# A change to a kernel

A Trainium2 kernel in Tile. Each change is traced through the code before it is run; then its result is given, and at the end why.

## The inputs

From the reference program:

~~~python
D_MODEL = 1024
BATCH = 1
SEQ = 512
DEPTH = 1
MEM_LEN = 256
EPS = 1e-6
MIX_WIDTH = D_MODEL
ML_WIDTH = MIX_WIDTH // 2
DA_WIDTH = MIX_WIDTH - ML_WIDTH
ML_HEADS = 4
ML_HEAD_DIM = ML_WIDTH // ML_HEADS
ML_CHUNK = 64
CONV_WIDTH = 4
DA_HEADS = 4
DA_VDIM = DA_WIDTH // DA_HEADS
DA_QK_DIM = DA_VDIM // 2
Q_BLOCK = 128
CA_HEADS = 4
CA_HEAD_DIM = D_MODEL // CA_HEADS
PEER_HEADS = 8
PEER_KEYS = 128
PEER_EXPERTS = PEER_KEYS * PEER_KEYS
PEER_TOPK = 16
PEER_DKEY = 128
PEER_HALF = PEER_DKEY // 2
PEER_BLOCK = 128
IN_SPLITS = (2 * ML_WIDTH,
             ML_WIDTH,
             ML_WIDTH,
             ML_HEADS,
             ML_HEADS,
             2 * DA_HEADS * DA_QK_DIM,
             2 * DA_HEADS * DA_QK_DIM,
             DA_WIDTH)
IN_WIDTH = sum(IN_SPLITS)
SPLIT_IDX = tuple(int(c) for c in np.cumsum(IN_SPLITS)[:-1])
kernel_name = "hymba_mlstm_diffattn_peer_layer"
~~~

The reference program's inputs, by name, type and shape:

~~~text
x: float32 [1, 512, 1024]
mem: float32 [1, 256, 1024]
norm_mix_g: float32 [1, 1024]
w_in: float32 [1, 1024, 3592]
conv_w: float32 [1, 4, 1024]
b_igate: float32 [1, 4]
b_fgate: float32 [1, 4]
ml_norm_g: float32 [1, 512]
lambda_q1: float32 [1, 64]
lambda_k1: float32 [1, 64]
lambda_q2: float32 [1, 64]
lambda_k2: float32 [1, 64]
da_norm_g: float32 [1, 512]
w_out: float32 [1, 1024, 1024]
norm_ca_g: float32 [1, 1024]
norm_mem_g: float32 [1, 1024]
w_cq: float32 [1, 1024, 1024]
w_ck: float32 [1, 1024, 1024]
w_cv: float32 [1, 1024, 1024]
w_co: float32 [1, 1024, 1024]
norm_ffn_g: float32 [1, 1024]
w_pq: float32 [1, 1024, 1024]
sub_keys: float32 [1, 8, 2, 128, 64]
peer_u: float32 [1, 16384, 1024]
peer_v: float32 [1, 16384, 1024]
final_norm_g: float32 [1024]
~~~

## The kernel

This version passes the check below. Parts that the changes do not touch are left out, as marked.

~~~python
from contextlib import ExitStack
import concourse.bass as bass
import concourse.tile as tile
from concourse import mybir
from concourse.masks import make_identity
from concourse._compat import with_exitstack
F32 = mybir.dt.float32
I32 = mybir.dt.int32
U32 = mybir.dt.uint32
F32R = mybir.dt.float32r
BF16 = mybir.dt.bfloat16
AF = mybir.ActivationFunctionType
OP = mybir.AluOpType
AX = mybir.AxisListType
PSUM = bass.MemoryType.PSUM
DRAM = bass.MemoryType.DRAM
P = 128
S = 512
D = 1024
ND = 8
MEM = 256
NB = S // P
EPS = 1e-6
NEG = -1.0e30
SLOPES = [2.0 ** (-2.0 * (h + 1)) for h in range(4)]
HEADS = 8
TOPK = 16
SLOTS = HEADS * TOPK
LAM_INIT = 0.2
NDENSE = 2
TD = NDENSE * P
U0A, U1A = (1,), ()
PACE = {"proj": 0.9, "ml": .8, "da": 1, "ca": 1.2, "route": 4, "W": .4, "dense": 2.1}
WJ = (("pool",), ("pool",))
WI = (("act", "dve", "abs", "dve"), ("act", "dve", "abs", "dve"))
LOW = ("pool",) * 8 + ('pool', 'dve', 'dve', 'dve', 'pool', 'dve', 'dve', 'dve')
LOW_FIRST = ('dve', 'dve', 'dve', 'dve', 'dve', 'dve', 'dve', 'dve')
PE_END = 111
def skewed(items, *stages, after=None):
    held = {}
    for i in range(len(items) + len(stages) - 1):
        for k, st in enumerate(stages):
            j = i - k
            if 0 <= j < len(items):
                held[j] = st(items[j], held.get(j))
                if k == len(stages) - 1:
                    del held[j]
        if after:
            after()
def at(t, *i):
    return tuple(x[i] for x in t) if isinstance(t, tuple) else t[i]
class Features:
    def __init__(self, parts):
        self.parts = parts
        self.per = ND // len(parts)
        self.split = isinstance(parts[0], tuple)
    def __call__(self, k, sl=slice(None)):
        return at(self.parts[k // self.per], slice(None), k % self.per, sl)
    def span(self, k, n, sl=slice(None)):
        k0 = k % self.per
        return at(self.parts[k // self.per], slice(None), slice(k0, k0 + n), sl)
def row_bcast(ap, n):
    return bass.AP(tensor=ap.tensor, offset=ap.offset, ap=[[0, P], [1, n]])
@with_exitstack
def layer_kernel(ctx, tc, x, mem, norm_mix_g, w_in, conv_w, b_igate, b_fgate, ml_norm_g,
                 lambda_q1, lambda_k1, lambda_q2, lambda_k2, da_norm_g, w_out, norm_ca_g,
                 norm_mem_g, w_cq, w_ck, w_cv, w_co, norm_ffn_g, w_pq, sub_keys, peer_u, peer_v,
                 final_norm_g, out):
    nc = tc.nc
    xf = x[0]
    w_in, w_out, w_cq, w_ck, w_cv, w_co, w_pq = (a[0] for a in (w_in, w_out, w_cq, w_ck, w_cv, w_co, w_pq))
    uf = peer_u[0]
    vf = peer_v[0]
    outf = out[0]
    const = ctx.enter_context(tc.tile_pool(name="const", bufs=1))
    keep = ctx.enter_context(tc.tile_pool(name="keep", bufs=1))
    dram = ctx.enter_context(tc.tile_pool(name="dram", bufs=1, space=DRAM))
    pctx = [ExitStack()]
    ctx.callback(lambda: pctx[0].close())
    def open_psum(name, **n):
        pctx[0].close()
        pool = pctx[0].enter_context(tc.tile_pool(name=name, bufs=1, space=PSUM))
        return [lambda nm, tag=tag, k=k: pool.tile([P, 512], F32, tag=tag, name=nm, bufs=k) for tag, k in n.items()]
    psums = open_psum("psumf", ps=3, pa=3, pb=2)
    def ps(name):
        return psums[0](name)
    def pa(name):
        return psums[1](name)
    def pb(name):
        return psums[2](name)
    ident = const.tile([P, P], F32, name="ident")
    make_identity(nc, ident)
    iota_n = const.tile([P, P], F32, name="iota_n")
    nc.gpsimd.iota(iota_n, pattern=[[1, P]], base=0, channel_multiplier=0,
                   allow_small_or_imprecise_dtypes=True)
    nhalf = const.tile([P, 4], F32, name="nhalf")
    nc.gpsimd.memset(nhalf, -0.5)
    iota_mk = const.tile([P, TOPK, TOPK], BF16, name="iota_mk")
    nc.vector.tensor_copy(iota_mk, iota_n[:, :TOPK].unsqueeze(2).to_broadcast([P, TOPK, TOPK]))
    zero_col = const.tile([P, 1], F32, name="zero_col")
    nc.gpsimd.memset(zero_col, 0.0)
    one_col = const.tile([P, 1], F32, name="one_col")
    nc.gpsimd.memset(one_col, 1.0)
    x2_d = dram.tile([S, D], F32, name="x2_d")
    h3_d = [dram.tile([P, D], F32, name=f"h3_d{i}") for i in range(NB)]
    def rstd_of(pool, ss, n, width, name, after=1.0, on_pool=False):
        r = pool.tile([P, n], F32, tag=f"rstd{n}", name=name, bufs=4)
# ... lines 108 to 113 left out
        v = pool.tile([P, n], F32, tag=f"rstv{n}", name=name + "v", bufs=2)
        t = pool.tile([P, n], F32, tag=f"rstt{n}", name=name + "t", bufs=2)
# ... lines 116 to 119 left out
        for _ in range(3):
# ... lines 121 to 127 left out
    bp = bctx.enter_context(tc.tile_pool(name="base", bufs=1))
    mp = fctx.enter_context(tc.tile_pool(name="mixers", bufs=1, side="right"))
    actx = ExitStack()
    home = [actx.enter_context(tc.tile_pool(name="first", bufs=1, side="right"))]
    rings = {"big": 4, "wr": 5, "wH": 2, "wL": 2}
    def ft(shape, tag, name, bufs=2, dt=F32):
        return home[0].tile(shape, dt, tag=tag, name=name, bufs=bufs)
    def mt(shape, tag, name, bufs=2, dt=F32):
        return mp.tile(shape, dt, tag=tag, name=name, bufs=bufs)
    def big(shape, name, dt=F32):
        return ft(shape, "big", name, bufs=rings["big"], dt=dt)
    group = [0]
    def whole(alloc):
        return lambda n, name: Features([alloc([P, ND, n], name)])
    def pair(n, name):
        if group[0]:
            return Features([tuple(big([P, ND, n], name + hl, F32R) for hl in "HL")])
        if n > P:
            return Features([big([P, ND, n], name)])
        return Features([u_tile(name, [P, ND, n])])
    def halves(n, name):
        if group[0]:
            return pair(n, name)
        per = min(ND, ND * P // n)
        return Features([tuple(u_tile(f"{name}{hl}{i}", [P, per, n], F32R) for hl in "HL") for i in range(ND // per)])
    def put(dst, src):
        if isinstance(dst, tuple):
            nc.scalar.copy(dst[0], src)
            nc.vector.tensor_sub(dst[1], src, dst[0].bitcast(F32))
        else:
            nc.scalar.copy(dst, src)
    def w2(name):
        return mt([P, 512], "w2", name, bufs=5)
    def w4(shape, name, dt=F32):
        return (home[0] if "w4" in rings else bp).tile(shape, dt, tag="w4", name=name, bufs=rings.get("w4", 3))
    def w_tile(shape, name):
        return ft(shape, "w", name, bufs=rings["w"])
    def w_chunk(src, c0, name):
        t = w_tile([P, ND, 256], name)
        nc.sync.dma_start(t, src[:, c0:c0 + 256].rearrange("(k p) c -> p k c", p=P))
        return t
    def load_x(src, T0, NT, name):
        t = big([P, NT, D], name)
        nc.sync.dma_start(t, src[T0 * P:(T0 + NT) * P, :].rearrange("(t p) d -> p t d", p=P))
        return t
    x_first = load_x(xf, 0, 1, "x0")
    rows = mp.tile([64, P], F32, name="rows")
# ... lines 175 to 180 left out
    cols = bp.tile([P, 64], F32, name="cols")
    nc.vector.tensor_copy(cols, cps[:, :64])
    wg = mp.tile([P, ND, 8], F32, name="wg")
    nc.sync.dma_start(wg, w_in[:, 2048:2056].rearrange("(k p) c -> p k c", p=P))
    wgs = tuple(mp.tile([P, ND, 8], F32R, name=f"wg{hl}") for hl in "HL")
    put(wgs, wg)
    def setup_small():
        g_ml = mp.tile([P, 512], F32, name="g_ml")
        nc.sync.dma_start(g_ml, row_bcast(ml_norm_g, 512))
        g_da = mp.tile([P, 512], F32, name="g_da")
        nc.sync.dma_start(g_da, row_bcast(da_norm_g, 512))
        g_ffn = bp.tile([P, D], F32, name="g_ffn")
# ... lines 193 to 196 left out
        lsum = mp.tile([P, 2], F32, name="lsum")
# ... lines 198 to 202 left out
        nlam = mp.tile([P, 1], F32, name="nlam")
# ... lines 204 to 208 left out
        skT = bp.tile([P, HEADS, P], F32, name="skT")
# ... lines 210 to 215 left out
    bi = mp.tile([4, 1], F32, name="bi")
    nc.sync.dma_start(bi, b_igate.rearrange("o h -> h o"))
    bf = mp.tile([4, 1], F32, name="bf")
    nc.sync.dma_start(bf, b_fgate.rearrange("o h -> h o"))
    caus = mp.tile([P, P], F32, name="caus")
# ... lines 221 to 229 left out
    for h in range(4):
        nb.append(mp.tile([P, S], F32, name=f"nb{h}"))
        nc.gpsimd.tensor_scalar(nb[h], dist, -SLOPES[h], None, op0=OP.mult)
    kT = mp.tile([P, 4, S], F32, name="kT")
    v1 = mp.tile([P, 4, 4, 132], F32, name="v1")
    nc.gpsimd.memset(v1[:, :, :, 128:132], 1.0)
    dakT = mp.tile([P, 4, S], F32, name="dakT")
    dav = mp.tile([P, 4, 512], F32, name="dav")
    zc = mp.tile([P, ND, 3], F32, name="zc")
    nc.gpsimd.memset(zc, 0.0)
    e_all = mp.tile([4, S], F32, name="e_all")
    Osc = mp.tile([4, 4], F32, name="Osc")
    nc.gpsimd.memset(Osc, 0.0)
    Qs = mp.tile([4, 5], F32, name="Qs")
    nc.gpsimd.memset(Qs, 0.0)
    EO = mp.tile([P, P], F32, name="EO")
    nc.gpsimd.memset(EO, 0.0)
    mk_d = dram.tile([P, ND, MEM], F32, name="mk_d")
    mv_d = dram.tile([P, 2, D], F32, name="mv_d")
    def three(o, l, r, start, stop):
        nc.tensor.matmul(o, lhsT=l[0], rhs=r[0], start=start, stop=False)
        nc.tensor.matmul(o, lhsT=l[0], rhs=r[1], start=False, stop=False)
        nc.tensor.matmul(o, lhsT=l[1], rhs=r[0], start=False, stop=stop)
    def product(o, l, r, start, stop):
        if isinstance(l, tuple):
            three(o, l, r, start, stop)
        else:
            nc.tensor.matmul(o, lhsT=l, rhs=r, start=start, stop=stop)
    lows = [0]
    def low(dst, src, high):
        kind = LOW[min(lows[0], len(LOW) - 8 + lows[0] % 8)] if group[0] else LOW_FIRST[lows[0] % 8]
        lows[0] += 1
        e = nc.gpsimd if kind == "pool" else nc.vector
        e.tensor_sub(dst, src, high.bitcast(F32))
    def w_parts(src, c0, name, split):
        for q in range(2):
            sh = [P, 4, 256]
            raw = ft(sh, "wr", f"{name}_{q}", bufs=rings["wr"])
            nc.sync.dma_start(raw, src[q * 512:(q + 1) * 512, c0:c0 + 256].rearrange("(k p) c -> p k c", p=P))
            if not split:
                yield range(4 * q, 4 * q + 4), raw
                continue
            if group[0] or rings["wH"] and lows[0] % 2:
                H = ft(sh, "wH", f"{name}H{q}", bufs=rings["wH"], dt=F32R)
            else:
                H = keep.tile(sh, F32R, tag="hv", name=f"{name}H{q}", bufs=2)
            L = ft(sh, "wL", f"{name}L{q}", bufs=rings["wL"], dt=F32R)
            nc.scalar.copy(H, raw)
            low(L, raw, H)
            yield range(4 * q, 4 * q + 4), (H, L)
    def sumsq(src, junk, name):
        ss = ft([P, 1], "ss", name, bufs=4)
        nc.scalar.activation(junk, src, AF.Square, accum_out=ss)
        return ss
    def to_features(src_tiles, gcol, name, alloc, gain_on_act=False):
        T = alloc(len(src_tiles) * P, name)
        for tt, st in enumerate(src_tiles):
            for q in range(2):
                tp = ps(f"{name}p{tt}{q}")
                for k in range(4):
                    kk = 4 * q + k
                    nc.tensor.transpose(tp[:, k * P:(k + 1) * P], st[:, kk * P:(kk + 1) * P], ident)
                tsl = slice(tt * P, (tt + 1) * P)
                dst = T.span(4 * q, 4, tsl)
                tpv = tp.rearrange("p (k t) -> p k t", k=4)
                if gcol is None:
                    put(dst, tpv)
                elif isinstance(dst, tuple) or gain_on_act:
                    for k in range(4):
                        col = gcol + 4 * q + k
                        g = cols[:, col:col + 1]
                        d = at(dst, slice(None), k)
                        h = d[0] if isinstance(d, tuple) else d
                        nc.scalar.activation(h, tpv[:, k, :], AF.Copy, scale=g)
# ... lines 304 to 309 left out
    def normed(tiles, gcol, name, on_pool, alloc):
        xs = []
        for tt, t in enumerate(tiles):
            o = w4([P, D], f"{name}x{tt}")
            r = rstd_of(home[0], sumsq(t, o, f"{name}s{tt}"), 1, D, f"{name}r{tt}", on_pool=on_pool)
            nc.vector.tensor_scalar(o, t, r[:, 0:1], None, op0=OP.mult)
            xs.append(o)
        return to_features(xs, gcol, name, alloc, gain_on_act=not on_pool)
    def proj_feat(src, c0, nf, T, n, name, evac, parts=w_parts):
        for c in range(nf // 2):
            o = [pa(f"{name}o{c}{j}") for j in range(2)]
            for ks, w in parts(src, c0 + c * 256, f"{name}w{c}", T.split):
                for j in range(2):
                    for k in ks:
                        product(o[j][:, :n], at(w, slice(None), k - ks[0], slice(j * P, (j + 1) * P)), T(k),
                                k == 0, k == ND - 1)
                    if ks[-1] == ND - 1:
                        evac(2 * c + j, o[j][:, :n])
            feed("proj", n // P)
    def proj_tok(src, c0, n, T, NT, name, evac, parts=w_parts):
        for c in range(0, n, 256):
            o = [pa(f"{name}o{c}_{tt}") for tt in range(NT)]
            for ks, w in parts(src, c0 + c, f"{name}w{c}", T.split):
                for tt in range(NT):
                    for k in ks:
                        product(o[tt][:, :256], T(k, slice(tt * P, (tt + 1) * P)), at(w, slice(None), k - ks[0]),
                                k == 0, k == ND - 1)
                    if ks[-1] == ND - 1:
                        evac(tt, c, o[tt][:, :256])
            feed("proj", NT)
    feeder, owed = [], [0.0]
    def feed(where, n=1):
        owed[0] += n * PACE[where]
        while owed[0] >= 1 and feeder:
            if next(feeder[0], None) is None:
                feeder.pop(0)
            else:
                owed[0] -= 1
    def mem_front():
        ms = [u_tile(f"mem{tt}") for tt in range(2)]
        for tt in range(2):
            nc.sync.dma_start(ms[tt], mem[0, tt * P:(tt + 1) * P, :])
        mT = normed(ms, 16, "mT", True, halves)
        mkT = big([P, ND, MEM], "mkT")
        def ev_k(f, o):
            nc.scalar.copy(mkT[:, f, :], o)
        proj_feat(w_ck, 0, ND, mT, MEM, "mk", ev_k)
        nc.sync.dma_start(mk_d, mkT)
        mv = big([P, 2, D], "mv")
        def ev_v(tt, c, o):
            nc.scalar.copy(mv[:, tt, c:c + 256], o)
        proj_tok(w_cv, 0, D, mT, 2, "mv", ev_v)
        nc.sync.dma_start(mv_d, mv)
    small, convs = [], [None]
    def queued_behind(ins, first):
        if first is not None:
            tc.add_manual_dep(ins.ins, first.ins.name,
                              mybir.DependencyInfo(mybir.DependencyClass.NoSync, mybir.DependencyReason.DATA))
    def mixers(T0, NT, hT):
        G = NT * P
        g = f"g{T0}_"
        gl = slice(T0 * P, T0 * P + G)
        gs = mt([P, 3, 8], "gs", f"gs{g}")
        for tt in range(NT):
            gp = ps(f"gp{g}{tt}")
            for k in range(ND):
                product(gp[:, :8], hT(k, slice(tt * P, (tt + 1) * P)), at(wgs if group[0] else wg, slice(None), k), k == 0, k == ND - 1)
            nc.scalar.copy(gs[:, tt, :], gp[:, :8])
        def row(name):
            return mt([4, G], "row", f"{name}{g}", bufs=6)
        ig, z, az, u, den = row("ig"), row("z"), row("az"), row("u"), row("dn")
        for dst, bias, w in ((ig, bi, 0), (z, bf, 1)):
            gr = ps(f"gr{g}{w}")
            for tt in range(NT):
                nc.tensor.transpose(gr[:4, tt * P:(tt + 1) * P], gs[:, tt, 4 * w:4 * w + 4], ident)
            nc.vector.tensor_scalar(dst, gr[:4, :G], bias[:, 0:1], None, op0=OP.add)
        nc.vector.scalar_tensor_tensor(az, z, -1.0, z, op0=OP.mult, op1=OP.max)
# ... lines 387 to 401 left out
        for tt in range(NT):
            T = T0 + tt
            sl = slice(tt * P, (tt + 1) * P)
            last = slice(tt * P + P - 1, tt * P + P)
            eb = e_all[:, T * P:(T + 1) * P]
            nc.vector.tensor_tensor_scan(c_[:, sl], one_col[:4].to_broadcast([4, P]), lf[:, sl], 0.0, op0=OP.mult, op1=OP.add)
# ... lines 408 to 412 left out
            for b in range(T + 1):
                nc.vector.tensor_scalar(EO[32 * b:32 * b + 4, :], e_all[:, b * P:(b + 1) * P],
                                        Osc[:, b:b + 1], None, op0=OP.add)
            ep = ps(f"ep{T}")
            nc.tensor.transpose(ep[:, :P], EO, ident)
            et = mt([P, P], "eo", f"eo{T}", bufs=3)
# ... lines 419 to 422 left out
        tp = ps(f"thp{g}")
        for tt in range(NT):
# ... lines 425 to 447 left out
        def ev_v(tt, c, o):
            h = c // P
            nc.scalar.copy(v1[:, T0 + tt, h:h + 2, 0:P], o.rearrange("p (h e) -> p h e", h=2))
# ... lines 451 to 455 left out
        def ev_o(tt, c, o):
            nc.scalar.activation(gsig[tt][:, c:c + 256], o, AF.Sigmoid)
            nc.vector.tensor_mul(gsig[tt][:, c:c + 256], gsig[tt][:, c:c + 256], g_ml[:, c:c + 256])
        proj_tok(w_in, 1536, 512, hT, NT, f"o{g}", ev_o)
        def ev_da(f, o):
            if f < 4:
                nc.scalar.mul(daqT[:, f, :], o, -0.125)
            else:
                nc.scalar.copy(dakT[:, f - 4, gl], o)
        proj_feat(w_in, 2056, 8, hT, G, f"da{g}", ev_da)
        def ev_dv(tt, c, o):
            nc.scalar.copy(dav[:, T0 + tt, c:c + 256], o)
# ... lines 468 to 514 left out
        for tt in range(NT):
# ... lines 516 to 521 left out
        def scores(it, _):
            tt, h = it
            T = T0 + tt
            L = (T + 1) * P
# ... lines 526 to 538 left out
        def combined(it, got):
            tt, h = it
            T = T0 + tt
            L = (T + 1) * P
# ... lines 543 to 555 left out
        def attended(it, got):
            tt, h = it
            T = T0 + tt
# ... lines 559 to 571 left out
        for tt in range(NT):
# ... lines 573 to 581 left out
        for tt in range(NT):
            nc.sync.dma_start(xs[tt], xf[(T0 + tt) * P:(T0 + tt + 1) * P, :])
        def ev_x(tt, c, o):
            nc.vector.tensor_add(xs[tt][:, c:c + 256], xs[tt][:, c:c + 256], o)
        proj_tok(w_out, 0, D, mixT, NT, f"wo{g}", ev_x)
        return xs
    def tail(blocks, xs, on_pool, one, turn):
        G = len(blocks) * P
        g = f"t{blocks[0]}_"
        g_ffn = small[2]
        chunks = {}
        def resident(src, c0, name, split=False):
            if name not in chunks:
                chunks[name] = w_chunk(src, c0, name)
            return [(range(ND), chunks[name])]
# ... lines 597 to 602 left out
        def ev_q(f, o):
            nc.scalar.mul(qc[:, f, :], o, 0.0625)
# ... lines 605 to 610 left out
        def attend(j, _):
            T = blocks[j]
# ... lines 613 to 627 left out
            def c_turned(h, pe):
                tp = ps(f"ct{T}{h}")
                for k in range(2):
                    nc.tensor.transpose(tp[:, k * P:(k + 1) * P], pe[:, k * P:(k + 1) * P], ident)
                pT = ft([P, 2, P], "ac", f"pT{T}{h}", bufs=2)
                nc.scalar.copy(pT, tp[:, :MEM].rearrange("p (k t) -> p k t", k=2))
                return pT
            def c_attended(h, pT):
                o = pb(f"co{T}{h}")
                for k in range(2):
                    for m_ in range(2):
                        nc.tensor.matmul(o[:, k * P:(k + 1) * P],
                                         lhsT=mv[:, m_, (2 * h + k) * P:(2 * h + k + 1) * P],
                                         rhs=pT[:, m_, :], start=m_ == 0, stop=m_ == 1)
                put(oT.span(2 * h, 2), o[:, :MEM].rearrange("p (k t) -> p k t", k=2))
# ... lines 643 to 646 left out
            def ev_c(_, c, o):
                nc.vector.tensor_add(xt[:, c:c + 256], xt[:, c:c + 256], o)
# ... lines 649 to 659 left out
        def asked(j, fT):
            T = blocks[j]
            pq = one([P, HEADS, P], f"pq{T}")
            def ev_p(f, o):
                nc.scalar.copy(pq[:, f, :], o)
            proj_feat(w_pq, 0, ND, fT, P, f"pq{g}" if group[0] else f"pq{T}", ev_p, parts)
            turn(T, pq)
        skewed(range(len(blocks)), attend, mixed, asked)
    def key_scores(T, pq, tile_):
        skT = small[4]
        scs = []
        for q in range(2):
            sc = tile_([P, 8, P], f"sc{T}{q}")
            sp2 = [ps(f"rs{T}{q}{c}") for c in range(2)]
            for w in range(4):
                for c in range(2):
                    h = 4 * q + w
                    nc.tensor.matmul(sp2[c][:, w * P:(w + 1) * P],
                                     lhsT=pq[64 * c:64 * c + 64, h, :],
                                     rhs=skT[64 * c:64 * c + 64, h, :], start=True, stop=True)
            for c in range(2):
                nc.scalar.copy(sc[:, 4 * c:4 * c + 4, :], sp2[c].rearrange("p (a n) -> p a n", a=4))
            scs.append(sc)
        return scs
    def route(T, scs, dense, tile_):
        gate = ft([P, SLOTS], "gate", f"gate{T}", bufs=1) if dense else keep.tile([P, SLOTS], F32, tag="gate", name=f"gate{T}", bufs=2)
        eidx = None if dense else keep.tile([P, SLOTS], I32, tag="eidx", name=f"eidx{T}", bufs=2)
        If = ft([P, SLOTS], "If", f"If{T}", bufs=1)
        Jf = ft([P, SLOTS], "Jf", f"Jf{T}", bufs=1)
        for q in range(2):
            sc = scs[q]
            tv = ft([P, 8, TOPK], "tv", f"tv{T}{q}", bufs=1)
            ti = ft([P, 8, TOPK], "ti", f"ti{T}{q}", bufs=1, dt=U32)
            for hc in range(8):
                a = sc[:, hc, :]
# ... lines 695 to 702 left out
            tvv = tv.rearrange("p (c h) k -> p h c k", c=2)
            for r0, r1, n in ((0, 4, 16), (4, 16, 4)):
                at = 0 if r0 == 0 else 64
                dst = cand[:, :, at:at + (r1 - r0) * n].rearrange("p h (a b) -> p h a b", b=n)
                sh = [P, 4, r1 - r0, n]
                nc.vector.tensor_tensor(dst, tvv[:, :, 0, r0:r1].unsqueeze(3).to_broadcast(sh),
                                        tvv[:, :, 1, :n].unsqueeze(2).to_broadcast(sh), op=OP.add)
            bv = ft([P, 4, TOPK], "bv", f"bv{T}{q}", bufs=1)
            bj = ft([P, 4, TOPK], "bj", f"bj{T}{q}", bufs=1, dt=U32)
            for h in range(4):
                a = cand[:, h, :]
# ... lines 714 to 717 left out
                nc.vector.max_index(bj[:, h, 8:], bv[:, h, 8:], a)
            ab = ft([P, 4, 64], "ab", f"ab{T}{q}", bufs=1, dt=U32)
            abf = ft([P, 4, 64], "abf", f"abf{T}{q}", bufs=1)
            rc = ft([P, 2, 64], "rc", f"rc{T}{q}", bufs=1, dt=BF16)
            bjf = bj.rearrange("p h k -> p (h k)")
            for r, (op, v) in enumerate(((OP.logical_shift_right, 4), (OP.logical_shift_right, 2),
                                         (OP.bitwise_and, 15), (OP.bitwise_and, 3))):
                nc.vector.tensor_scalar(ab[:, r, :], bjf, v, None, op0=op)
# ... lines 726 to 729 left out
            nc.vector.tensor_add(rc[:, 1, :], abf[:, 2, :], abf[:, 3, :])
            sl = slice(64 * q, 64 * q + 64)
            eq = tile_([P, 8, 256], f"eq{T}{q}", BF16)
            tb = tile_([P, 8, 256], f"tb{T}{q}", BF16)
            nc.scalar.copy(tb.rearrange("p c (m k) -> p c m k", k=TOPK), tf.unsqueeze(3).to_broadcast([P, 8, TOPK, TOPK]))
            for c in range(2):
                nc.vector.tensor_tensor(eq[:, 4 * c:4 * c + 4, :].rearrange("p h (m k) -> p h m k", k=TOPK),
# ... lines 737 to 742 left out
            for c, dst in ((0, If), (1, Jf)):
                e = eq[:, 4 * c:4 * c + 4, :]
                nc.vector.tensor_add(dst[:, sl].rearrange("p (h k) -> p h k", h=4), e[:, :, :16], e[:, :, 16:32])
            if not dense:
                nc.vector.scalar_tensor_tensor(eidx[:, sl], If[:, sl], float(P), Jf[:, sl], op0=OP.mult, op1=OP.add)
            gt = gate[:, sl].rearrange("p (h k) -> p h k", h=4)
            nc.vector.tensor_tensor(gt, bv, bv[:, :, 0:1].to_broadcast([P, 4, TOPK]), op=OP.subtract)
# ... lines 750 to 753 left out
            nc.vector.tensor_tensor(gt, gt, gsum.unsqueeze(2).to_broadcast([P, 4, TOPK]), op=OP.mult)
            feed("route")
        if not dense:
            return eidx, gate
        tr = ft([P, 3, P], "tr", f"tr{T}")
        tp = ps(f"trp{T}")
        for i, t in enumerate((If, Jf, gate)):
            nc.tensor.transpose(tp[:, i * P:(i + 1) * P], t, ident)
        nc.scalar.copy(tr, tp[:, :3 * P].rearrange("p (a t) -> p a t", a=3))
        return tr
    def u_tile(name, shape=(P, D), dt=F32):
        return keep.tile(list(shape), dt, tag="u", name=name, bufs=4)
    def gather(src, eidx, s, name):
        u = u_tile(name)
        g = nc.gpsimd.indirect_dma_start(out=u, out_offset=None, in_=src,
                                         in_offset=bass.IndirectOffsetOnAxis(ap=eidx[:, s:s + 1], axis=0))
        if in_step[0] or on_pe[0]:
            tc.keep_in_program_order(g)
        return u
    def finish(blocks, ys):
        dma = nc.gpsimd if blocks[0] < NB - NDENSE else nc.sync
        x2s = []
        for T in blocks:
            x2s.append(u_tile(f"x2_{T}"))
            dma.dma_start(x2s[-1], x2_d[T * P:(T + 1) * P, :])
        gf = u_tile(f"gf{blocks[0]}")
        dma.dma_start(gf, row_bcast(final_norm_g, D))
        rs = []
        for T, x2, y in zip(blocks, x2s, ys):
            if isinstance(y, list):
                for n in range(2):
                    sl = slice(n * 512, (n + 1) * 512)
                    nc.vector.tensor_add(x2[:, sl], x2[:, sl], y[n])
                y = keep.tile([P, D], F32, tag="hv", name=f"yj{T}", bufs=2)
            else:
                nc.vector.tensor_add(x2, x2, y)
            ss = keep.tile([P, 1], F32, tag="yss", name=f"yss{T}", bufs=2)
            nc.scalar.activation(y, x2, AF.Square, accum_out=ss)
            rs.append(rstd_of(keep, ss, 1, D, f"yr{T}", on_pool=True))
        for T, x2, r in zip(blocks, x2s, rs):
            for n in range(2):
                sl = slice(n * 512, (n + 1) * 512)
                nc.vector.scalar_tensor_tensor(x2[:, sl], x2[:, sl], r[:, 0:1], gf[:, sl], op0=OP.mult, op1=OP.mult)
                nc.sync.dma_start(outf[T * P:(T + 1) * P, sl], x2[:, sl])
    in_step = [False]
    coefs, on_pe, lane = {}, [False], [None]
    def sparse_dots(T, eidx, gate, aside):
        h3 = keep.tile([P, D], F32, tag="hv", name=f"h3k{T}", bufs=2)
        nc.sync.dma_start(h3, h3_d[T])
        act = keep.tile([P, SLOTS], F32, tag="act", name=f"act{T}", bufs=1)
        for s in range(SLOTS):
            u = gather(uf, eidx, s, f"u{T}_{s}")
            if s % 8 in aside:
                nc.gpsimd.tensor_tensor(u, u, h3, op=OP.mult)
                nc.scalar.activation(u, u, AF.Copy, accum_out=act[:, s:s + 1])
            else:
                nc.vector.scalar_tensor_tensor(u, u, 1.0, h3, op0=OP.mult, op1=OP.mult,
                                               accum_out=act[:, s:s + 1])
            yield s
        nc.scalar.activation(act, act, AF.Gelu)
        nc.vector.tensor_mul(gate, act, gate)
        coefs[T] = gate
    def sparse_sums(T, eidx):
        act = coefs[T]
        acc = keep.tile([P, D], F32, tag="hv", name=f"vacc{T}", bufs=2)
        pe, last = None, None
        for s in range(SLOTS):
            v = gather(vf, eidx, s, f"v{T}_{s}")
            c = act[:, s:s + 1]
            if on_pe[0] and 0 < s <= PE_END:
                if pe is None:
                    pe = [pa(f"vpe{T}{n}") for n in range(2)]
                dg = rp.tile([P, P], F32, tag="dg", name=f"dg{T}_{s}", bufs=3)
                nc.scalar.activation(dg, ident, AF.Copy, scale=c)
                for n in range(2):
                    nc.tensor.matmul(pe[n], lhsT=dg, rhs=v[:, n * 512:(n + 1) * 512],
                                     start=last is None, stop=s == PE_END)
                last = s
            elif s == 0:
                nc.vector.tensor_scalar(acc, v, c, None, op0=OP.mult)
            else:
                nc.vector.scalar_tensor_tensor(acc, v, c, acc, op0=OP.mult, op1=OP.add)
            if pe and s == PE_END:
                for n in range(2):
                    sl = slice(n * 512, (n + 1) * 512)
                    nc.vector.tensor_add(acc[:, sl], acc[:, sl], pe[n])
                pe = None
            lane[0] = pe
            yield s
        finish([T], [acc])
    def tiles(t, n):
        return [t[:, tt, :] for tt in range(n)]
    x1 = mixers(0, 1, normed([x_first[:, 0, :]], 0, "hT0", True, pair))
    pqs = {}
    tail([0], x1, True, w4, pqs.__setitem__)
    actx.close()
    group[0] = 1
    lows[0] = 0
    home[0] = fctx.enter_context(tc.tile_pool(name="second", bufs=1, side="right", reuse_waits="tile"))
    rings.update({"big": 3, "wr": 3, "wH": 2, "wL": 2})
    x_next = load_x(xf, 1, 3, "x1")
    hT1 = normed([x_next[:, tt, :] for tt in range(3)], 0, "hT1", True, pair)
    r0 = route(0, key_scores(0, pqs[0], w4), False, w4)
    feeder.append(sparse_dots(0, *r0, aside=U0A))
    feeder.append(sparse_sums(0, r0[0]))
    x1 = mixers(1, 3, hT1)
    fctx.close()
    rp = rctx.enter_context(tc.tile_pool(name="routes", bufs=1, side="right", reuse_waits="tile"))
    home[0] = bctx.enter_context(tc.tile_pool(name="tail", bufs=1, reuse_waits="tile"))
    rings.update({"big": 2, "w": 8, "w4": 6})
    scs = {}
    def wide(shape, name):
        return rp.tile(shape, F32, tag="sc", name=name, bufs=4)
    def scratch(shape, name, dt=F32):
        return rp.tile(shape, dt, tag="rt", name=name, bufs=2)
    def score(T, pq):
        scs[T] = key_scores(T, pq, wide)
    order = [2, 3, 1]
    tail(order, [x1[T - 1] for T in order], True, w4, score)
    bctx.close()
    home[0] = rp
    psums[:] = open_psum("psumd", ps=4, pa=4)
    on_pe[0] = True
    trs = [route(T, scs[T], True, scratch) for T in (2, 3)]
    r1 = route(1, scs[1], False, scratch)
    feeder.append(sparse_dots(1, *r1, aside=U1A))
    feeder.append(sparse_sums(1, r1[0]))
    wp = ctx.enter_context(tc.tile_pool(name="wpool", bufs=1, reuse_waits="tile"))
    W = wp.tile([P, P, TD], F32, name="W")
    op = rctx.enter_context(tc.tile_pool(name="onehot", bufs=1, reuse_waits="tile"))
    for tt in range(NDENSE):
        tr = trs[tt]
        ng = op.tile([P, P], F32, tag="ng", name=f"ng{tt}", bufs=2)
        nc.scalar.mul(ng, tr[:, 2, :], -1.0)
        for t4 in range(0, P, 4):
            oj = op.tile([P, 4, P], F32, tag="oj", name=f"oj{tt}{t4}", bufs=4)
            oi = op.tile([P, 4, P], F32, tag="oi", name=f"oi{tt}{t4}", bufs=4)
            wps = ps(f"wps{tt}{t4}")
            kj, ki = (k[tt][t4 // 4 % len(k[tt])] for k in (WJ, WI))
            rj, ri, rg = (tr[:, a, t4:t4 + 4] for a in (1, 0, 2))
            for kind, o, r in ((kj, oj, rj), (ki, oi, ri)):
# ... lines 895 to 917 left out
            for q in range(4):
                nc.tensor.matmul(wps[:, q * P:(q + 1) * P], lhsT=oj[:, q, :], rhs=oi[:, q, :],
                                 start=True, stop=True)
            feed("W")
            c0 = tt * P + t4
            nc.scalar.copy(W[:, :, c0:c0 + 4], wps.rearrange("p (t i) -> p i t", t=4))
    rctx.close()
    dp = ctx.enter_context(tc.tile_pool(name="dense", bufs=1, side="right", reuse_waits="tile"))
    early = {}
    def wt_(shape, tag, name, bufs, dt=F32):
        return early.pop(name, None) or dp.tile(shape, dt, tag=tag, name=name, bufs=bufs)
    for tag, names, n, dt in (("uL", ("uL00", "uL01"), 512, F32R), ("vL", ("vL00", "vL01"), 512, F32R),
                              ("vH", ("vH00", "vH01"), 512, F32R), ("vR", ("vd00", "vd01"), 512, F32)):
        for nm in names:
            early[nm] = dp.tile([P, n], dt, tag=tag, name=nm, bufs=3 if tag == "vR" else 2)
    hH = dp.tile([P, ND, TD], F32R, name="hH")
    hL = dp.tile([P, ND, TD], F32R, name="hL")
    for tt in range(NDENSE):
        for q in range(2):
            f = wt_([P, 512], "ud" if tt and q else "uH", f"h3d{tt}{q}", 3)
            nc.sync.dma_start(f, h3_d[NB - NDENSE + tt][:, q * 512:(q + 1) * 512])
            fv = f.rearrange("p (k t) -> p k t", k=4)
            sl = (slice(None), slice(4 * q, 4 * q + 4), slice(tt * P, (tt + 1) * P))
            nc.scalar.copy(hH[sl], fv)
            nc.vector.tensor_sub(hL[sl], fv, hH.bitcast(F32)[sl])
    acc = [[pa(f"acc{tt}{n}") for n in range(2)] for tt in range(NDENSE)]
    uT, vs, pp = {}, {}, {}
    def load_u(i):
        uT[i] = []
        for q in range(2):
            u = wt_([P, 512], "ud", f"ud{i}{q}", 3)
            nc.sync.dma_start(u, uf[i * P:(i + 1) * P, q * 512:(q + 1) * 512])
            tp = ps(f"ut{i}{q}")
            for k in range(4):
                nc.tensor.transpose(tp[:, k * P:(k + 1) * P], u[:, k * P:(k + 1) * P], ident)
            H = wt_([P, 512], "uH", f"uH{i}{q}", 3, F32R)
            L = wt_([P, 512], "uL", f"uL{i}{q}", 2, F32R)
            nc.scalar.copy(H, tp)
            nc.vector.tensor_sub(L, tp, H.bitcast(F32))
            uT[i].append((H, L))
    def load_v(i):
        vs[i] = []
        for n in range(2):
            v = wt_([P, 512], "vR", f"vd{i}{n}", 3)
            L = wt_([P, 512], "vL", f"vL{i}{n}", 2, F32R)
            H = wt_([P, 512], "vH", f"vH{i}{n}", 2, F32R)
            nc.sync.dma_start(v, vf[i * P:(i + 1) * P, n * 512:(n + 1) * 512])
            nc.scalar.copy(H, v)
            nc.gpsimd.tensor_sub(L, v, H.bitcast(F32))
            vs[i].append((H, L))
    def apply_u(i):
        o = ps(f"ua{i}")
        for q in range(2):
            H, L = uT[i][q]
            for k in range(4):
                kk = 4 * q + k
                sl = slice(k * P, (k + 1) * P)
                three(o[:, :TD], (H[:, sl], L[:, sl]), (hH[:, kk, :], hL[:, kk, :]), kk == 0, kk == ND - 1)
        del uT[i]
        a = wt_([P, TD], "ga", f"ga{i}", 1)
        nc.scalar.activation(a, o[:, :TD], AF.Gelu)
        nc.vector.tensor_mul(a, a, W[:, i, :])
        H = wt_([P, TD], "pH", f"pH{i}", 2, F32R)
        L = wt_([P, TD], "pL", f"pL{i}", 2, F32R)
        nc.scalar.copy(H, a)
        nc.vector.tensor_sub(L, a, H.bitcast(F32))
        pp[i] = (H, L)
    def apply_v(i):
        H, L = pp.pop(i)
        for tt in range(NDENSE):
            sl = slice(tt * P, (tt + 1) * P)
            for n in range(2):
                three(acc[tt][n], (H[:, sl], L[:, sl]), vs[i][n], i == 0, i == P - 1)
        del vs[i]
    while lane[0]:
        feed("W")
    on_pe[0] = False
    in_step[0] = True
    for i in range(P + 2):
        feed("dense")
        if i < P:
            load_u(i)
        if 1 <= i <= P:
            load_v(i - 1)
            apply_u(i - 1)
        if i >= 2:
            apply_v(i - 2)
    owed[0] = 1e9
    feed("dense")
    finish([2, 3], acc)
_INS = ["x", "mem", "norm_mix_g", "w_in", "conv_w", "b_igate", "b_fgate", "ml_norm_g", "lambda_q1", "lambda_k1",
        "lambda_q2", "lambda_k2", "da_norm_g", "w_out", "norm_ca_g", "norm_mem_g", "w_cq", "w_ck", "w_cv", "w_co",
        "norm_ffn_g", "w_pq", "sub_keys", "peer_u", "peer_v", "final_norm_g"]
_OUTS = [((1, S, D), "float32")]
def kernel(**inputs):
    import numpy as _np
    import concourse.bacc as _bacc
    import concourse.tile as _tile
    from concourse import mybir as _mybir
    from concourse.bass_utils import run_bass_kernel_spmd as _run
    nc = _bacc.Bacc("TRN2", target_bir_lowering=False, num_devices=1)
    arrays, args = {}, []
    for name in _INS:
        a = _np.ascontiguousarray(inputs[name])
        arrays[f"in_{name}_dram"] = a
        args.append(nc.dram_tensor(f"in_{name}_dram", a.shape, _mybir.dt.from_np(a.dtype), kind="ExternalInput").ap())
    for i, (shape, dtype) in enumerate(_OUTS):
        dt = _mybir.dt.from_np(_np.dtype(dtype))
        args.append(nc.dram_tensor(f"out_{i}_dram", shape, dt, kind="ExternalOutput").ap())
    with _tile.TileContext(nc, schedule_with_timeline_sim=True) as tc:
# ... lines 1028 to 1031 left out
~~~

## The check

Each version is built for the chip and then run in the instruction-level simulator with its race detector on. The run must end, and the outputs must be finite and agree with the reference within bounds. A version can fail by a data race, a semaphore race, a deadlock, NaN or inf, wrong values, a read of memory that it has not written, or a refusal by the build. The simulator fills memory that was never written with NaN and refuses most reads of bytes that still belong to an earlier tile. Tile gives a tile its slot at its first write; tiles of one tag take their slots in the order in which the code first writes them, while other ready work may be reordered; a deadlock over slots is found when the kernel is built.

## Change 1, to the kernel above

~~~diff
--- before.py
+++ after.py
@@ -30,7 +30,7 @@
 NDENSE = 2
 TD = NDENSE * P
 U0A, U1A = (1,), ()
-PACE = {"proj": 0.9, "ml": .8, "da": 1, "ca": 1.2, "route": 4, "W": .4, "dense": 2.1}
+PACE = {"proj": 0.9, "ml": .8, "da": 1, "ca": 1.2, "route": 4, "W": .4, "half": 1.05}
 WJ = (("pool",), ("pool",))
 WI = (("act", "dve", "abs", "dve"), ("act", "dve", "abs", "dve"))
 LOW = ("pool",) * 8 + ('pool', 'dve', 'dve', 'dve', 'pool', 'dve', 'dve', 'dve')
@@ -65,7 +65,7 @@
 def layer_kernel(ctx, tc, x, mem, norm_mix_g, w_in, conv_w, b_igate, b_fgate, ml_norm_g,
                  lambda_q1, lambda_k1, lambda_q2, lambda_k2, da_norm_g, w_out, norm_ca_g,
                  norm_mem_g, w_cq, w_ck, w_cv, w_co, norm_ffn_g, w_pq, sub_keys, peer_u, peer_v,
-                 final_norm_g, out):
+                 final_norm_g, peer_ut, out):
     nc = tc.nc
     xf = x[0]
     w_in, w_out, w_cq, w_ck, w_cv, w_co, w_pq = (a[0] for a in (w_in, w_out, w_cq, w_ck, w_cv, w_co, w_pq))
@@ -338,6 +338,7 @@
                         evac(tt, c, o[tt][:, :256])
             feed("proj", NT)
     feeder, owed = [], [0.0]
+    in_step, on_pe, in_psum = [False], [False], [None]
     def feed(where, n=1):
         owed[0] += n * PACE[where]
         while owed[0] >= 1 and feeder:
@@ -763,13 +764,21 @@
         return tr
     def u_tile(name, shape=(P, D), dt=F32):
         return keep.tile(list(shape), dt, tag="u", name=name, bufs=4)
+    to_gather, ahead = [], []
     def gather(src, eidx, s, name):
         u = u_tile(name)
         g = nc.gpsimd.indirect_dma_start(out=u, out_offset=None, in_=src,
                                          in_offset=bass.IndirectOffsetOnAxis(ap=eidx[:, s:s + 1], axis=0))
-        if in_step[0] or on_pe[0]:
+        if on_pe[0]:
             tc.keep_in_program_order(g)
         return u
+    def gathered():
+        while to_gather and len(ahead) < (4 if in_step[0] else 1):
+            ahead.append(gather(*to_gather.pop(0)))
+        return ahead.pop(0)
+    def plan(T, eidx):
+        for src, c in ((uf, "u"), (vf, "v")):
+            to_gather.extend((src, eidx, s, f"{c}{T}_{s}") for s in range(SLOTS))
     def finish(blocks, ys):
         dma = nc.gpsimd if blocks[0] < NB - NDENSE else nc.sync
         x2s = []
@@ -795,14 +804,19 @@
                 sl = slice(n * 512, (n + 1) * 512)
                 nc.vector.scalar_tensor_tensor(x2[:, sl], x2[:, sl], r[:, 0:1], gf[:, sl], op0=OP.mult, op1=OP.mult)
                 nc.sync.dma_start(outf[T * P:(T + 1) * P, sl], x2[:, sl])
-    in_step = [False]
-    coefs, on_pe, lane = {}, [False], [None]
+    coefs, lane = {}, [None]
     def sparse_dots(T, eidx, gate, aside):
-        h3 = keep.tile([P, D], F32, tag="hv", name=f"h3k{T}", bufs=2)
-        nc.sync.dma_start(h3, h3_d[T])
+        if in_psum[0]:
+            tmp = u_tile(f"h3s{T}")
+            nc.sync.dma_start(tmp, h3_d[T])
+            h3 = in_psum[0](f"h3p{T}")
+            nc.scalar.copy(h3, tmp)
+        else:
+            h3 = keep.tile([P, D], F32, tag="hv", name=f"h3k{T}", bufs=2)
+            nc.sync.dma_start(h3, h3_d[T])
         act = keep.tile([P, SLOTS], F32, tag="act", name=f"act{T}", bufs=1)
         for s in range(SLOTS):
-            u = gather(uf, eidx, s, f"u{T}_{s}")
+            u = gathered()
             if s % 8 in aside:
                 nc.gpsimd.tensor_tensor(u, u, h3, op=OP.mult)
                 nc.scalar.activation(u, u, AF.Copy, accum_out=act[:, s:s + 1])
@@ -815,10 +829,10 @@
         coefs[T] = gate
     def sparse_sums(T, eidx):
         act = coefs[T]
-        acc = keep.tile([P, D], F32, tag="hv", name=f"vacc{T}", bufs=2)
+        acc = in_psum[0](f"vaccp{T}") if in_psum[0] else keep.tile([P, D], F32, tag="hv", name=f"vacc{T}", bufs=2)
         pe, last = None, None
         for s in range(SLOTS):
-            v = gather(vf, eidx, s, f"v{T}_{s}")
+            v = gathered()
             c = act[:, s:s + 1]
             if on_pe[0] and 0 < s <= PE_END:
                 if pe is None:
@@ -854,6 +868,7 @@
     x_next = load_x(xf, 1, 3, "x1")
     hT1 = normed([x_next[:, tt, :] for tt in range(3)], 0, "hT1", True, pair)
     r0 = route(0, key_scores(0, pqs[0], w4), False, w4)
+    plan(0, r0[0])
     feeder.append(sparse_dots(0, *r0, aside=U0A))
     feeder.append(sparse_sums(0, r0[0]))
     x1 = mixers(1, 3, hT1)
@@ -876,8 +891,6 @@
     on_pe[0] = True
     trs = [route(T, scs[T], True, scratch) for T in (2, 3)]
     r1 = route(1, scs[1], False, scratch)
-    feeder.append(sparse_dots(1, *r1, aside=U1A))
-    feeder.append(sparse_sums(1, r1[0]))
     wp = ctx.enter_context(tc.tile_pool(name="wpool", bufs=1, reuse_waits="tile"))
     W = wp.tile([P, P, TD], F32, name="W")
     op = rctx.enter_context(tc.tile_pool(name="onehot", bufs=1, reuse_waits="tile"))
@@ -921,52 +934,59 @@
             feed("W")
             c0 = tt * P + t4
             nc.scalar.copy(W[:, :, c0:c0 + 4], wps.rearrange("p (t i) -> p i t", t=4))
+    while lane[0]:
+        feed("W")
+    on_pe[0] = False
     rctx.close()
+    pools = pctx[0].enter_context
+    pctx[0].close()
+    pq_ = pctx[0].enter_context(tc.tile_pool(name="psume", bufs=1, space=PSUM))
+    in_psum[0] = lambda nm: pq_.tile([P, D], F32, tag="hv", name=nm, bufs=1)
     dp = ctx.enter_context(tc.tile_pool(name="dense", bufs=1, side="right", reuse_waits="tile"))
-    early = {}
-    def wt_(shape, tag, name, bufs, dt=F32):
-        return early.pop(name, None) or dp.tile(shape, dt, tag=tag, name=name, bufs=bufs)
-    for tag, names, n, dt in (("uL", ("uL00", "uL01"), 512, F32R), ("vL", ("vL00", "vL01"), 512, F32R),
-                              ("vH", ("vH00", "vH01"), 512, F32R), ("vR", ("vd00", "vd01"), 512, F32)):
-        for nm in names:
-            early[nm] = dp.tile([P, n], dt, tag=tag, name=nm, bufs=3 if tag == "vR" else 2)
+    def half(tag, name, bufs, dt=F32):
+        return dp.tile([P, 512], dt, tag=tag, name=name, bufs=bufs)
     hH = dp.tile([P, ND, TD], F32R, name="hH")
     hL = dp.tile([P, ND, TD], F32R, name="hL")
     for tt in range(NDENSE):
         for q in range(2):
-            f = wt_([P, 512], "ud" if tt and q else "uH", f"h3d{tt}{q}", 3)
+            f = half("uH", f"h3d{tt}{q}", 4)
             nc.sync.dma_start(f, h3_d[NB - NDENSE + tt][:, q * 512:(q + 1) * 512])
             fv = f.rearrange("p (k t) -> p k t", k=4)
             sl = (slice(None), slice(4 * q, 4 * q + 4), slice(tt * P, (tt + 1) * P))
             nc.scalar.copy(hH[sl], fv)
             nc.vector.tensor_sub(hL[sl], fv, hH.bitcast(F32)[sl])
-    acc = [[pa(f"acc{tt}{n}") for n in range(2)] for tt in range(NDENSE)]
-    uT, vs, pp = {}, {}, {}
+    acc = [[pq_.tile([P, 512], F32, tag="acc", name=f"acc{tt}{n}", bufs=4) for n in range(2)] for tt in range(NDENSE)]
+    plan(1, r1[0])
+    feeder.append(sparse_dots(1, *r1, aside=U1A))
+    feeder.append(sparse_sums(1, r1[0]))
+    raw_u, raw_v, uT, vs, pp, uo = {}, {}, {}, {}, {}, {}
     def load_u(i):
+        raw_u[i] = keep.tile([P, D], F32, tag="hv", name=f"ud{i}", bufs=2)
+        nc.sync.dma_start(raw_u[i], peer_ut[i])
+    def load_v(i):
+        raw_v[i] = [half("vR", f"vd{i}{n}", 3) for n in range(2)]
+        for n in range(2):
+            nc.sync.dma_start(raw_v[i][n], vf[i * P:(i + 1) * P, n * 512:(n + 1) * 512])
+    def split_u(i):
         uT[i] = []
+        r = raw_u.pop(i)
         for q in range(2):
-            u = wt_([P, 512], "ud", f"ud{i}{q}", 3)
-            nc.sync.dma_start(u, uf[i * P:(i + 1) * P, q * 512:(q + 1) * 512])
-            tp = ps(f"ut{i}{q}")
-            for k in range(4):
-                nc.tensor.transpose(tp[:, k * P:(k + 1) * P], u[:, k * P:(k + 1) * P], ident)
-            H = wt_([P, 512], "uH", f"uH{i}{q}", 3, F32R)
-            L = wt_([P, 512], "uL", f"uL{i}{q}", 2, F32R)
-            nc.scalar.copy(H, tp)
-            nc.vector.tensor_sub(L, tp, H.bitcast(F32))
+            sl = slice(q * 512, (q + 1) * 512)
+            H = half("uH", f"uH{i}{q}", 4, F32R)
+            L = half("uL", f"uL{i}{q}", 3, F32R)
+            nc.scalar.copy(H, r[:, sl])
+            nc.vector.tensor_sub(L, r[:, sl], H.bitcast(F32))
             uT[i].append((H, L))
-    def load_v(i):
+    def split_v(i):
         vs[i] = []
-        for n in range(2):
-            v = wt_([P, 512], "vR", f"vd{i}{n}", 3)
-            L = wt_([P, 512], "vL", f"vL{i}{n}", 2, F32R)
-            H = wt_([P, 512], "vH", f"vH{i}{n}", 2, F32R)
-            nc.sync.dma_start(v, vf[i * P:(i + 1) * P, n * 512:(n + 1) * 512])
+        for n, v in enumerate(raw_v.pop(i)):
+            H = half("vH", f"vH{i}{n}", 3, F32R)
+            L = half("vL", f"vL{i}{n}", 2, F32R)
             nc.scalar.copy(H, v)
             nc.gpsimd.tensor_sub(L, v, H.bitcast(F32))
             vs[i].append((H, L))
     def apply_u(i):
-        o = ps(f"ua{i}")
+        o = uo[i] = pq_.tile([P, 512], F32, tag="ua", name=f"ua{i}", bufs=2)
         for q in range(2):
             H, L = uT[i][q]
             for k in range(4):
@@ -974,36 +994,53 @@
                 sl = slice(k * P, (k + 1) * P)
                 three(o[:, :TD], (H[:, sl], L[:, sl]), (hH[:, kk, :], hL[:, kk, :]), kk == 0, kk == ND - 1)
         del uT[i]
-        a = wt_([P, TD], "ga", f"ga{i}", 1)
+    def gate_u(i):
+        o = uo[i]
+        a = o[:, TD:2 * TD]
         nc.scalar.activation(a, o[:, :TD], AF.Gelu)
         nc.vector.tensor_mul(a, a, W[:, i, :])
-        H = wt_([P, TD], "pH", f"pH{i}", 2, F32R)
-        L = wt_([P, TD], "pL", f"pL{i}", 2, F32R)
+        H = dp.tile([P, TD], F32R, tag="pH", name=f"pH{i}", bufs=2)
         nc.scalar.copy(H, a)
-        nc.vector.tensor_sub(L, a, H.bitcast(F32))
+        pp[i] = H
+    def low_p(i):
+        H = pp[i]
+        L = dp.tile([P, TD], F32R, tag="pL", name=f"pL{i}", bufs=2)
+        nc.vector.tensor_sub(L, uo.pop(i)[:, TD:2 * TD], H.bitcast(F32))
         pp[i] = (H, L)
     def apply_v(i):
         H, L = pp.pop(i)
-        for tt in range(NDENSE):
-            sl = slice(tt * P, (tt + 1) * P)
-            for n in range(2):
+        for n in range(2):
+            for tt in range(NDENSE):
+                sl = slice(tt * P, (tt + 1) * P)
                 three(acc[tt][n], (H[:, sl], L[:, sl]), vs[i][n], i == 0, i == P - 1)
         del vs[i]
-    while lane[0]:
-        feed("W")
-    on_pe[0] = False
     in_step[0] = True
-    for i in range(P + 2):
-        feed("dense")
-        if i < P:
-            load_u(i)
-        if 1 <= i <= P:
-            load_v(i - 1)
-            apply_u(i - 1)
-        if i >= 2:
-            apply_v(i - 2)
+    load_u(0)
+    load_u(1)
+    load_v(0)
+    with tc.manual_schedule(engines={mybir.EngineType.PE, mybir.EngineType.DVE, mybir.EngineType.Activation,
+                                     mybir.EngineType.Pool}):
+        split_u(0)
+        for i in range(P + 1):
+            if i + 2 < P:
+                load_u(i + 2)
+            if i + 1 < P:
+                load_v(i + 1)
+            if i < P:
+                apply_u(i)
+            if i + 1 < P:
+                split_u(i + 1)
+            feed("half")
+            if i < P:
+                gate_u(i)
+            feed("half")
+            if i < P:
+                low_p(i)
+                split_v(i)
+            if i >= 1:
+                apply_v(i - 1)
     owed[0] = 1e9
-    feed("dense")
+    feed("half")
     finish([2, 3], acc)
 _INS = ["x", "mem", "norm_mix_g", "w_in", "conv_w", "b_igate", "b_fgate", "ml_norm_g", "lambda_q1", "lambda_k1",
         "lambda_q2", "lambda_k2", "da_norm_g", "w_out", "norm_ca_g", "norm_mem_g", "w_cq", "w_ck", "w_cv", "w_co",
@@ -1017,8 +1054,10 @@
     from concourse.bass_utils import run_bass_kernel_spmd as _run
     nc = _bacc.Bacc("TRN2", target_bir_lowering=False, num_devices=1)
     arrays, args = {}, []
-    for name in _INS:
-        a = _np.ascontiguousarray(inputs[name])
+    laid = dict(inputs)
+    laid["peer_ut"] = _np.asarray(inputs["peer_u"]).reshape(P, P, ND, P).transpose(0, 3, 2, 1).reshape(P, P, D)
+    for name in _INS + ["peer_ut"]:
+        a = _np.ascontiguousarray(laid[name])
         arrays[f"in_{name}_dram"] = a
         args.append(nc.dram_tensor(f"in_{name}_dram", a.shape, _mybir.dt.from_np(a.dtype), kind="ExternalInput").ap())
     for i, (shape, dtype) in enumerate(_OUTS):
~~~

### Trace

**Step 1. The hunks.**
- `PACE`: "dense": 2.1 becomes "half": 1.05.
- The signature gains `peer_ut`. The host builds it and appends it after `_INS`.
- `in_step`, `on_pe`, `in_psum` are created earlier.
- `to_gather`, `ahead`, `gathered`, `plan`: gathers go through one shared list, into keep tag "u" (4 slots).
- `sparse_dots`/`sparse_sums`: with `in_psum` set, h3 and acc are [P, 1024] F32 PSUM tiles. A temporary "u" tile `h3s{T}` feeds h3.
- `plan(0, ...)` comes early. T=1's feeders move after W.
- The lane loop moves before `rctx.close()`. PSUM is reopened as psume: hv, acc, ua.
- The dense stage gets new tags, uses keep "hv" for `ud`, and issues under `manual_schedule` with split stages.

**Step 2. Names and host layout.** Is `peer_ut` bound and laid out correctly? The args are `_INS`, then `peer_ut`, then the output, matching `final_norm_g, peer_ut, out`. `reshape(P, P, ND, P).transpose(0, 3, 2, 1)` gives [i, d, k, j], so `peer_ut[i]` row d, column k*128+j, holds u[i*128+j, k*128+d]. The removed transposes left the same layout in H. It agrees with `H[:, sl]` as lhsT. No remaining `feed("dense")` looks up the removed PACE key.

**Step 3. PSUM space and operands.** hv takes 1 x 4 KiB = 2 banks, acc 4 banks, ua 2 banks: 8 of 8. `h3` in PSUM is read only by `nc.vector.scalar_tensor_tensor`, because `U1A = ()` makes `s % 8 in aside` false, so GpSimd never touches it for T=1. Each Vector op here has at most one PSUM tensor input: (v, acc), (u, h3), (x2, y), (a, W), (a, H). Writes are F32. `a = o[:, TD:2 * TD]` lies in the bank of its own finished product. Its matmuls are done before Gelu reads, and `low_p` pops that tile. The next ua tile has another bank. Legal.

**Step 4. Dense rings.** i=0: `split_u(0)` reads ud0; load_u(2) takes the slot that split frees. `apply_u(0)`, `split_u(1)`: uH needs 4 slots for two i and has 4; uL has 3, and uL11 waits for a PE read already issued. `gate_u(0)`, `low_p(0)`, `split_v(0)`.

i=1: `split_v(1)` comes before `apply_v(0)`. vL has 2 slots, so vL10 waits for the PE reads of vL00 in `apply_v(0)`. Does PE wait on Pool in turn? PE's queue holds `apply_u(1)`, then `apply_v(0)`, and these need uH1/uL1, hH/hL, vs[0] and pp[0], all produced earlier. No cycle. A middle trip, i=64, has the same shape. At i=128 only `apply_v(127)` and the two `feed("half")` calls run, with stop at `i == P - 1`.

vR has 3 slots: vd{i+1}1 waits for split_v(i), whose inputs are already loaded. The later vR tiles behind it merely wait.

**Step 5. Space.** dp in KiB: uH 8, uL 6, vR 6, vH 6, vL 4, pH 2, pL 2, hH+hL 16 = 50. The old tags came to 51. No growth.

**Step 6. Gathers for T=1 alone.** With `ahead` empty, `sparse_dots(1)` writes h3s1, then gathers u1_0..u1_3 with `in_step` on. The fourth waits for the Scalar copy of h3s1, already issued. Afterwards each gather reuses the tile consumed one step before. At dots' end v1_0..v1_2 are ahead, which is what sums needs. At s=127 the list is empty, so `finish([1], ...)` has slots for x2_1 and gf1. Sound.

**Step 7. What if T=0 is unfinished when dense starts?** `while lane[0]: feed("W")` stops once s reaches `PE_END` = 111. It does not drain the feeder; steps 112 to 127 and `finish([0], [acc])` can remain. Then `plan(1, r1[0])` extends the same `to_gather`, and `in_step[0] = True` raises the depth to 4.

Take s=124: ahead is v124..v127, pop v124. s=125: u1_0 is gathered. s=126: u1_1. s=127: u1_2, leaving ahead = u1_0, u1_1, u1_2. Then the generator resumes into `finish([0], ...)`: x2_0 takes the fourth slot after v127, and gf0 needs a fifth.

x2_0 is released only after `scalar_tensor_tensor(x2, x2, r, gf)` and the store, which need gf0. u1_0 is released only by the dot in `sparse_dots(1)`, whose h3 comes through h3s1, a later "u" tile first written after gf0. Nothing can free a slot: a closed cycle, independent of the schedule.

**Step 8. Is T=0 really unfinished?** It needs 256 units plus one more call. Units from printed `feed("proj")` calls are countable:
- mixers(0,1): 14 input chunks and 4 output chunks x 0.9 = 16.2.
- mem_front: 8 x 1.8 = 14.4, if called before.
- tail([0]): about 12 x 0.9 = 10.8.
- mixers(1,3): 18 x 2.7 = 48.6.
- tail(order): about 32.4.

Sum 122.4. Routes: four calls x 2 x 4 = 32. W: 64 x 0.4 = 25.6. Total 180. `owed` keeps what builds up while the feeder is empty, so the early units count.

The "ml", "da" and "ca" feeds are in left-out lines. If each `skewed` loop feeds once per trip, with 2 stages for "ml" and 3 for "da" and "ca", they give roughly 17.6 + 20 + 28.8 = 66, for 246 in all. That puts T=0 at about s=118 of the sums, 10 short. The exact count cannot be closed from the printed lines. The removed setting points the same way: 130 x 2.1 = 273 covers 256 units of T=1 and about 17 more, the 16 steps after `PE_END` and a little.

**Step 9. Correction on keep "hv".** Would vacc0, still alive, also block ud1? With slots taken from a free pool, ud1 can use ud0's slot after `split_u(0)`, so this adds no separate cycle.

**Step 10. Weighing.** Values, PSUM space and the dense rings hold. The serious place is the shared gather list crossing from T=0 into T=1 while `finish([0])` needs two "u" tiles. If the feeder is still in T=0 at the dense stage, the slots deadlock at build. The estimate leans that way, though omitted feeds could finish T=0 earlier and give a pass. The forecast is a deadlock, with real uncertainty.

Verdict before the run: it deadlocks (chance of passing: 45 in 100).

### Result

The version deadlocked.

~~~text
DeadlockException: Deadlock detected!
Tile gf0_9183 (needed by I-9184, InstDMACopy from kernel.py::789) is waiting for a slot of tag 'u' of pool 'keep' (bufs=4); all of that tag's slots are held by u1_0_9040, u1_1_9106, u1_2_9115, x2_0_9181.
Tile vd61_9145 (needed by I-9147, InstDMACopy from kernel.py::969) is waiting for a slot of tag 'vR' of pool 'dense' (bufs=3); all of that tag's slots are held by vd50_9069, vd51_9070, vd60_9144.
Tile ud9_9316 (needed by I-9317, InstDMACopy from kernel.py::965) is waiting for a slot of tag 'hv' of pool 'keep' (bufs=2); all of that tag's slots are held by ud7_9142, ud8_9241.
If the tiles on a line above must be live at the same time, raise bufs= for their tag or give some of them another tag.
  line 1066, in kernel: with _tile.TileContext(nc, schedule_with_timeline_sim=True) as tc:
~~~

## Trying a fix

Step 7 found this fault. The message's `gf0` is its fifth tile: `u1_0`, `u1_1`, `u1_2` and `x2_0` hold the four slots of `u`. The `vR` and `hv` lines wait behind it. `gathered` must not prefetch past its own block.

~~~diff
--- before.py
+++ after.py
@@ -773,6 +773,6 @@
             tc.keep_in_program_order(g)
         return u
-    def gathered():
-        while to_gather and len(ahead) < (4 if in_step[0] else 1):
+    def gathered(eidx):
+        while to_gather and to_gather[0][1] is eidx and len(ahead) < (4 if in_step[0] else 1):
             ahead.append(gather(*to_gather.pop(0)))
         return ahead.pop(0)
@@ -817,5 +817,5 @@
         act = keep.tile([P, SLOTS], F32, tag="act", name=f"act{T}", bufs=1)
         for s in range(SLOTS):
-            u = gathered()
+            u = gathered(eidx)
             if s % 8 in aside:
                 nc.gpsimd.tensor_tensor(u, u, h3, op=OP.mult)
@@ -833,5 +833,5 @@
         pe, last = None, None
         for s in range(SLOTS):
-            v = gathered()
+            v = gathered(eidx)
             c = act[:, s:s + 1]
             if on_pe[0] and 0 < s <= PE_END:
~~~

Both generators of a block share one `eidx`, so the prefetch still crosses from dots to sums but stops before the next block. `ahead` is then empty when `finish([0], [acc])` takes `x2_0` and `gf0`, and `h3s1` comes before `u1_0`. No tile or byte is added. The risk is a second fault hidden so far: the two-bank PSUM tiles of block 1, or the last trips under `manual_schedule`. A pass is more likely than not. Chance of passing: 76 in 100.

The patched version passed the check.

The run confirms the repair; the patched version was not run on a chip. The patch cures the fault: `to_gather[0][1] is eidx` keeps block 1's gathers out of block 0's last steps. It gives up the overlap of the first three of those gathers with these steps, and keeps the prefetch from dots into sums and the depth of 4. That the `vR` and `hv` waits stand behind `gf0` is likely; the message does not link them.

## Why change 1 failed

The rule is the one stated in the check: tiles of one tag are first written in code order. A later "u" tile therefore cannot be placed ahead of `gf0` to let the prefetched tiles be consumed.

In the passing kernel each `gather` was called by the step that consumed it, so no "u" tile of T=1 existed when T=0 finished.

On a chip. The build stops while the instructions are being ordered, so no program exists and nothing reaches a chip.

The trace in hindsight. The forecast was right. Step 7 decided it, and the message lists exactly its four holders and its waiting tile.

The projection, route and W counts in step 8 recount to 122.4 + 32 + 25.6 = 180. The further 66 units rest on left-out feeds and were a guess, marked as such. The result settles that doubt: T=0 was still unfinished, since x2_0 appears after u1_2. Step 5 recounts to 50 KiB. Step 9 fits the message, where `ud7` and `ud8` hold "hv" and vacc0 does not.

The fault of step 7 is absent from the patched version, which passed.

To carry over. When a change lets one shared prefetch list run across two work items, trace the last steps of the first item: count the next item's prefetched tiles together with every tile of the same tag that the first item's ending must hold at once.
